# A change to a kernel

A Trainium2 kernel in raw Bass. Each change is traced through the code before it is run; then its result is given, and at the end why.

## The inputs

From the reference program:

~~~python
D_MODEL = 2048
BATCH = 1
SEQ = 512
DEPTH = 2
HEAD_DIM = 128
ROPE_DIM = HEAD_DIM // 4
ROPE_THETA = 500000.0
Q_BLOCK = 128
NSA_HEADS = 6
NSA_KV_HEADS = 2
NSA_GROUP = NSA_HEADS // NSA_KV_HEADS
CMP_LEN = 32
CMP_STRIDE = 16
SLC_LEN = 64
SLC_TOPK = 16
WINDOW = 512
FORCE_BONUS = 1.0e4
GDN_HEADS = 6
GDN_CONV = 4
GDN_CHUNK = 64
SB_HEADS = 4
NSA_W = NSA_HEADS * HEAD_DIM
KV_W = NSA_KV_HEADS * HEAD_DIM
GDN_W = GDN_HEADS * HEAD_DIM
SB_W = SB_HEADS * HEAD_DIM
MIX_W = NSA_W + GDN_W + SB_W
IN_SPLITS = (NSA_W, KV_W, KV_W, KV_W, KV_W, KV_W, KV_W, 3 * NSA_HEADS, NSA_W,
             3 * GDN_W, GDN_HEADS, GDN_HEADS, GDN_W,
             SB_W, SB_W, SB_W, SB_W)
IN_COLS = sum(IN_SPLITS)
DEEPNORM_ALPHA = (2 * DEPTH) ** 0.25
DEEPNORM_BETA = (8 * DEPTH) ** -0.25
LN_EPS = 1e-5
RMS_EPS = 1e-6
NEG_INF = -1e30
kernel_name = 'hybrid_nsa_gdn_stickbreak_trunk'
~~~

The reference program's inputs, by name, type and shape:

~~~text
x: float32 [1, 512, 2048]
c: float32 [1, 2048]
positions: int32 [1, 512]
w_mod: float32 [2, 2048, 6144]
b_mod: float32 [2, 6144]
w_in: float32 [2, 2048, 8222]
w_out: float32 [2, 2048, 2048]
ln_g: float32 [2, 2048]
ln_b: float32 [2, 2048]
cmp_pe_k: float32 [2, 32, 128]
cmp_pe_v: float32 [2, 32, 128]
cmp_w1_k: float32 [2, 4096, 128]
cmp_w2_k: float32 [2, 128, 128]
cmp_w1_v: float32 [2, 4096, 128]
cmp_w2_v: float32 [2, 128, 128]
gdn_conv_w: float32 [2, 4, 2304]
gdn_a_log: float32 [2, 6]
gdn_dt_bias: float32 [2, 6]
gdn_norm_g: float32 [2, 128]
~~~

## The kernel

This version passes the check below. Parts that the changes do not touch are left out, as marked.

~~~python
from contextlib import ExitStack
import numpy as np
import concourse.bass as bass
from concourse import mybir
F32 = mybir.dt.float32
F32R = mybir.dt.float32r
I32 = mybir.dt.int32
ALU = mybir.AluOpType
ACT = mybir.ActivationFunctionType
AX = mybir.AxisListType.X
P = 128
DEPTH, SEQ, DM, HD = 2, 512, 2048, 128
ROPE_HALF, ROPE_THETA = 16, 500000.0
KVH, GROUP, CMP_LEN, CMP_STRIDE = 2, 3, 32, 16
GDN_H, TAPS, CHUNK, HALF_C = 6, 4, 128, 64
SB_H = 4
NSA_H = KVH * GROUP
NSA_W, KV_W, GDN_W, SB_W = 6 * HD, 2 * HD, 6 * HD, 4 * HD
N_CMP = (SEQ - CMP_LEN) // CMP_STRIDE + 1
SCALE = HD ** -0.5
ALPHA = (2 * DEPTH) ** 0.25
LN_EPS, RMS_EPS, NEG = 1e-5, 1e-6, -1e30
WIDTHS = (NSA_W, KV_W, KV_W, KV_W, KV_W, KV_W, KV_W, 18, NSA_W, GDN_W, GDN_W, GDN_W, 6, 6, GDN_W,
          SB_W, SB_W, SB_W, SB_W)
STARTS = [0]
# ... lines 26 to 29 left out
KT = DM // P
TT = SEQ // P
NS = 4
HALF = 8 * P
N_SMALL = 30
MIX_T = (NSA_W + GDN_W + SB_W) // P
SMALL_HALVES = 4
def mixed(tiles, m_each, m_first=0):
    items, m = [], m_first
    for i, t in enumerate(tiles):
        for half in range(2):
            items.append(("C", t, half))
            items += [("M", m + j) for j in range(m_each)]
            m += m_each
    return items
def group_items(has_next):
    items = mixed((0, 1), 0) + [("D", i) for i in range(8)] + mixed(range(2, 8), 0)
    if not has_next:
        return items + mixed(range(8, 14), 0)
    return items + mixed((8, 9), 2) + mixed((10, 11), 2, 8) + mixed((12, 13), 4, 16)
LOT = 4
N_LOTS = GDN_H + SB_H
FIRST_TILE = mixed([0], 0)
GDN_ITEMS = mixed(range(LOT), 0)
SB_ITEMS = mixed(range(LOT), 1)
SB_2_ITEMS = mixed(range(2), 2)
SB_3_ITEMS = mixed(range(1), 0) + [("M", m) for m in range(8)]
GROUP_TILES = 14
LAYER_TILES = KVH * GROUP_TILES + (N_LOTS - 1) * LOT
OUT_HALVES = 2 * KT
LEVELS = (2, 4, 8, 16, 32)
# ... lines 61 to 76 left out
LAYOUTS = [layout(l < DEPTH - 1) for l in range(DEPTH)]
STREAM_AT = [sum(a["end"] - SMALL_HALVES for a in LAYOUTS[:l]) for l in range(DEPTH)]
HALVES_AT = [sum(a["end"] for a in LAYOUTS[:l]) for l in range(DEPTH)]
SPLITS = SMALL_HALVES + 2 * LAYER_TILES + OUT_HALVES
SMALL = {"w2": 2 * HD, "taps": TAPS * 18, "norm_g": 1, "pe": 2 * CMP_LEN,
         "dt_bias": GDN_H, "a_log": GDN_H, "ln_before": 2 * KT}
SMALL_AT, SMALL_W = {}, 0
# ... lines 84 to 86 left out
def constants():
# ... lines 88 to 100 left out
    for m in (1,) + LEVELS:
        lower = (row // (2 * m) == col // (2 * m)) & (row % (2 * m) >= m) & (col % (2 * m) < m)
        blocks[f"mergeT{m}"] = np.tile(lower.T[:HALF_C, :HALF_C], (2, 1))
# ... lines 104 to 115 left out
    misc[:2 * ROPE_HALF, 0] = np.tile(inv, 2)
# ... lines 117 to 122 left out
def build(nc, x, positions, c, b_mod, mod0, small_cols, stream, small, lns, const, out, where, layers=DEPTH):
    x_norm = nc.dram_tensor("x_norm", (TT, P, DM), F32, kind="Internal").ap()
    ctx = ExitStack()
    with ctx:
        def sb(name, shape, dt=F32):
            return ctx.enter_context(nc.sbuf_tensor(name, shape, dt))
# ... lines 129 to 161 left out
        def C(name, parts=P):
            at, n = where[name]
            return cst[0:parts, at:at + n]
        def small_part(name):
            at, n = SMALL_AT[name]
            return sm_all[:, at:at + n]
# ... lines 168 to 177 left out
        bank = [ctx.enter_context(nc.psum_tensor(f"bank{i}", [P, SEQ], F32)) for i in range(8)]
        PJ, SB_, TB, OB, MB = bank[0:2], bank[2:4], bank[4:6], bank[6], bank[7]
        XT = [bank[4], bank[5], bank[2], bank[3]]
        ODD = [bank[0], bank[1], bank[6], bank[7]]
        def A(i, parts=P):
            return arena[0:parts, i, :]
        def tiles(ap):
            return ap.rearrange("p (t n) -> p t n", t=TT)
        def over(ap, shape):
            return ap.broadcast_to(shape)
        BIG, NARROW, LOWER = (P, TT, P), (P, TT, HALF_C), (HALF_C, TT, HALF_C)
        NW = TT * HALF_C
        TOP, LOW = slice(0, HALF_C), slice(HALF_C, P)
        def narrow(ap):
            return ap[:, 0:NW].rearrange("p (t n) -> p t n", t=TT)
        def own(ap, half):
            at = (TOP, LOW)[half]
            return tiles(ap)[at, :, at]
        def cross(ap):
            return tiles(ap)[TOP, :, LOW]
# ... lines 198 to 207 left out
        def S(name):
            if name not in semaphores:
                semaphores[name] = ctx.enter_context(nc.semaphore(name))
            return semaphores[name]
        inv_both = A(11)
        inv_n, invT_n = narrow(A(11)), narrow(A(11)[:, NW:])
        lT_n = narrow(A(12))
        masked = [narrow(A(14)), narrow(A(14)[:, NW:])]
        lv_n = narrow(A(17))
        lastT = last_CT[:, :].rearrange("p (t n) -> p t n", t=TT)
        hid_tanh = A(16, N_CMP)[:, 0:2 * HD].rearrange("p (a n) -> p a n", a=2)
        CREDITS = {"mod_used": NS, "split_used": 2, "p_copied": 1, "rot_used": 1, "exp_done": 1,
# ... lines 220 to 226 left out
        def after(name, n):
            return n + CREDITS.get(name, 0)
# ... lines 229 to 233 left out
        def spread(n, weights):
            at = [round(n * sum(weights[:s]) / sum(weights)) for s in range(len(weights) + 1)]
            return [b - a for a, b in zip(at, at[1:])]
        N_LEVELS = len(LEVELS) + 1
        REC = 3 + 2 * N_LEVELS + 1
        GDN_STEPS = REC + 2 * TT + 1
        gdn_weights = [3] * 3 + [1.1] * (REC - 3) + [1.3] * (GDN_STEPS - REC)
        gdn_fill = spread(LOT * KT, gdn_weights)
        SB_STEPS = TT + 2
# ... lines 243 to 245 left out
        NSA_STEPS = 11
        nsa_fill = spread(2 * KT, [1, 2] + [1] * (NSA_STEPS - 2))
        MOD_STEPS = [{s: (s, s + 1) for s in range(8)}, {s: (8 + s, 9 + s) for s in range(8)},
                     {s: (16 + 2 * s, 18 + 2 * s) for s in range(8)}]
        def ended(fill, s):
            return range(sum(fill[:s]) // KT, sum(fill[:s + 1]) // KT)
        def parts(fill, s):
            a, b = sum(fill[:s]), sum(fill[:s + 1])
            spans = [(i, max(a - i * KT, 0), min(b - i * KT, KT)) for i in range(sum(fill) // KT)]
            return [x for x in spans if x[1] < x[2]]
        def tile_of_lot(l, n):
            return l * LAYER_TILES + KVH * GROUP_TILES + (n - 1) * LOT
        def split_of_group(l, g):
            return l * SPLITS + SMALL_HALVES + g * (2 * GROUP_TILES)
        def split_of_lot(l, n):
            return l * SPLITS + SMALL_HALVES + 2 * KVH * GROUP_TILES + (n - 1) * (2 * LOT)
        def turn_of_group(l, g):
            return (HALVES_AT[l] + LAYOUTS[l]["group"]) // NS + g * (LAYOUTS[l]["group_len"] // NS)
        def place(l, kind, p, more=0):
            at = HALVES_AT[l] + LAYOUTS[l][kind] + p
            return at % NS, at // NS + more
        turn_of_out = [(HALVES_AT[l] + LAYOUTS[l]["out"]) // NS for l in range(DEPTH)]
        sums_before = [2 + l + 2 * min(l, DEPTH - 1) for l in range(DEPTH)]
        @block.sync
        def _(sp):
            sp.dma_start(cst[:, :], const).then_inc(S("const_in"), 16)
# ... lines 272 to 287 left out
                def load(first, n):
                    with sp.Fori(0, n // NS) as n4:
                        for i in range(NS):
                            sp.wait_ge(S(f"raw_free{i}"), n4 + ((HALVES_AT[l] + first) // NS + 1))
                            sp.dma_start(ring[:, i, :], stream[bass.ds(
                                n4 * NS + (STREAM_AT[l] + first - SMALL_HALVES + i), 1)].rearrange(
                                    "a p n -> (a p) n")).then_inc(S(f"slot_in{i}"), 16)
# ... lines 295 to 308 left out
        def _(pe):
            mm, tr = pe.matmul, pe.transpose
            def each_tile(dst, lhs, rhs):
                for t in range(TT):
                    at = slice(t * P, (t + 1) * P)
                    last = mm(dst[:, at], lhs[:, at], rhs[:, at], start=True, stop=True)
                return last
            def each_block(dst, lhs, rhs):
                for t in range(TT):
                    for rows in (TOP, LOW):
                        last = mm(dst[rows, t, :], lhs[rows, t, :], rhs[rows, t, :], start=True, stop=True)
                return last
            def transposes(dst, src):
                for t in range(TT):
                    at = slice(t * P, (t + 1) * P)
                    last = tr(dst[:, at], src[:, at], ident)
                return last
# ... lines 326 to 338 left out
            def lot_products(l, h, fill, s):
                for i, k0, k1 in parts(fill, s):
                    column_tile(tile_of_lot(l, 1) + h * LOT + (i + 1), split_of_lot(l, 1) + h * (2 * LOT) + 2 * (i + 1),
                                (i + 1) % 2, k0, k1)
            def reduce_mod(sums, n):
                pe.wait_ge(S("mod_sum"), n)
                for k in range(KT):
                    last = mm(MB[:, k:k + 1], sums[:, k * P:(k + 1) * P], ones[:, 0:1], start=True, stop=True)
                last.then_inc(S("mod_done"), 1)
# ... lines 348 to 351 left out
            for l in range(layers):
# ... lines 353 to 388 left out
                with pe.Fori(0, KVH) as g:
                    G = l * KVH + g
                    def load_tile(tile, k0=0, k1=KT):
                        column_tile(l * LAYER_TILES + g * GROUP_TILES + tile,
                                    split_of_group(l, g) + 2 * tile, tile % 2, k0, k1)
                    def copied(tile):
                        pe.wait_ge(S("p_copied"), after("p_copied", l * LAYER_TILES + g * GROUP_TILES + tile + 1))
                    def compress(which):
                        pe.wait_ge(S("blocks_ready"), G * 2 + which + 1)
                        for q4 in range(4):
                            pe.wait_ge(S(f"slot_in{q4}"), (turn_of_group(l, g) + (which + 2)) * 16)
                            for i in range(CMP_LEN // 4):
                                t = q4 * (CMP_LEN // 4) + i
                                last = mm(TB[which][0:N_CMP, 0:HD], blocks_kv[which][:, t * N_CMP:(t + 1) * N_CMP],
                                          ring[:, q4, i * HD:(i + 1) * HD],
                                          start=(t == 0), stop=(t == CMP_LEN - 1))
                            last.then_inc(S(f"raw_free{q4}"), 1)
                    def rotate(j, x):
                        pe.wait_ge(S("rot_used"), after("rot_used", G * 6 + j))
                        mm(MB[0:32, 0:x.shape[1]], C("rot"), x, start=True, stop=True)\
                            .then_inc(S("rot_done"), 1)
# ... lines 410 to 439 left out
                    for r in range(GROUP):
                        H = G * GROUP + r
                        q = qT[r % 2]
                        for s in range(NSA_STEPS):
# ... lines 444 to 456 left out
                            if 1 <= s <= 8:
                                u = s - 1
                                i, keys, w = u % TT, (kS, kW)[u // TT], (u % TT + 1) * P
                                if u == 1:
                                    pe.wait_ge(S("cmp_scored"), H + 1)
                                pe.wait_ge(S("exp_done"), after("exp_done", H * 8 + max(u - 1, 0)))
                                mm(SB_[(u + 1) % 2][:, 0:w], q[:, w - P:w], keys[:, 0:w], start=True, stop=False)
                                mm(SB_[(u + 1) % 2][:, w - P:w], ident_r[:, :], causal_r[:, :],
# ... lines 465 to 477 left out
                            if 2 <= s <= 9:
                                u = s - 2
                                pe.wait_ge(S("pt_ready"), after("pt_ready", H * 8 + max(u - 1, 0)))
                                pe.wait_ge(S("probs"), H * 8 + u + 1)
                                for j in range(u % TT + 1):
                                    last = tr(TB[(u + 1) % 2][:, j * P:(j + 1) * P],
                                              prob[u % 2][:, j * P:(j + 1) * P], ident)
                                last.then_inc(S("pt_done"), 1)
                            if 3 <= s <= 10:
                                u = s - 3
                                i, vals = u % TT, (vS, vW)[u // TT]
                                pe.wait_ge(S("pt_ready"), after("pt_ready", H * 8 + u + 1))
                                for j in range(i + 1):
                                    last = mm(OB[:, i * P:(i + 1) * P], vals[:, j * P:(j + 1) * P],
                                              probT[u % 2][:, j * P:(j + 1) * P], start=False,
                                              stop=(j == i), skip_group_check=True)
                                last.then_inc(S("pv_done"), 1)
                    if l < DEPTH - 1:
                        reduce_mod(acc, g + (sums_before[l] + 1))
                def front(h, part):
                    F = l * GDN_H + h
                    if part == "norm_k":
                        pe.wait_ge(S("gdn_sq"), F * 2 + 1)
                        mm(MB[:, :], ones, A(2), start=True, stop=True).then_inc(S("gdn_norm"), 1)
                    if part == "norm_q":
                        pe.wait_ge(S("gdn_sq"), F * 2 + 2)
                        pe.wait_ge(S("gdn_rsqrt"), F * 2 + 1)
                        mm(MB[:, :], ones, A(3), start=True, stop=True).then_inc(S("gdn_norm"), 1)
                    if part == "decay":
                        pe.wait_ge(S("gdn_gsel"), F + 1)
                        mm(SB_[1][:, :], ones, A(12), start=True, stop=True).then_inc(S("gdn_gcb"), 1)
                def tail(h):
                    pe.wait_ge(S("gdn_osq"), l * GDN_H + h + 1)
                    mm(SB_[1][:, :], ones, A(13), start=True, stop=True).then_inc(S("gdn_no"), 1)
                def delta(h, first, last):
                    D = l * GDN_H + h
                    def ready(name):
                        pe.wait_ge(S(name), D + 1)
                    for s in range(GDN_STEPS):
                        lot_products(l, h, gdn_fill, s)
                        if s == 0:
                            ready("gdn_k")
                            pe.wait_ge(S("rec_state"), after("rec_state", D * 5))
                            each_tile(TB[1], A(0), A(0)).then_inc(S("gdn_kk"), 1)
                            ready("gdn_q")
                            each_tile(SB_[0], A(7), A(0)).then_inc(S("gdn_qk"), 1)
                            transposes(TB[0], A(0)).then_inc(S("gdn_kT"), 1)
                        if s == 1:
                            ready("gdn_egb")
                            ready("gdn_lower")
                            transposes(MB, A(3)).then_inc(S("gdn_lT"), 1)
                            if not first:
                                tail(h - 1)
                        if s == 2:
                            ready("gdn_lT_copied")
                            ready("gdn_intra")
                            transposes(MB, A(17)).then_inc(S("gdn_iT"), 1)
                        for v in range(len(LEVELS)):
                            if s == 3 + 2 * v:
                                pe.wait_ge(S("gdn_ct"), D * 5 + v + 1)
                                pe.wait_ge(S("gdn_T"), D * 6 + v + 1)
                                each_block(narrow(TB[1]), masked[v % 2], inv_n).then_inc(S("gdn_CT"), 1)
                            if s == 4 + 2 * v:
                                pe.wait_ge(S("gdn_lv"), D * 6 + v + 1)
                                each_block(narrow(SB_[0]), invT_n, lv_n)
                                each_block(narrow(SB_[0][:, NW:]), lv_n, invT_n).then_inc(S("gdn_TCT"), 1)
                                if v == 1:
                                    pe.wait_ge(S("y_ready"), after("y_ready", l * 16 + NSA_H + h))
                                    ready("gdn_v")
                                    transposes(OB, A(10)).then_inc(S("gdn_vT"), 1)
                        if s == REC - 3:
                            pe.wait_ge(S("gdn_T"), D * 6 + 6)
                            for t in range(TT):
                                made = mm(narrow(TB[1])[LOW, t, :], lastT[:, t, :], inv_n[TOP, t, :], start=True, stop=True)
                            made.then_inc(S("gdn_CT"), 1)
                        if s == REC - 2:
                            pe.wait_ge(S("gdn_lv"), D * 6 + 6)
                            pe.wait_ge(S("gdn_Tt"), D * 2 + 1)
                            for t in range(TT):
                                made = mm(narrow(SB_[0])[TOP, t, :], lv_n[LOW, t, :], own(inv_T, 1)[:, t, :],
                                          start=True, stop=True)
                            made.then_inc(S("gdn_TCT"), 1)
                        if s == REC - 1:
                            pe.wait_ge(S("gdn_Tt"), D * 2 + 2)
                            each_tile(TB[0], A(1), inv_T).then_inc(S("gdn_w"), 1)
                        if REC <= s < GDN_STEPS - 1:
                            i, second = (s - REC) // 2, (s - REC) % 2
                            at = slice(i * P, (i + 1) * P)
                            if not second:
                                mm(SB_[0][:, 0:HD], inv_T[:, at], A(8)[:, at], start=True, stop=False)
                                if i == 0:
                                    ready("gdn_w_copied")
                                    ready("gdn_qh")
                                    ready("gdn_i_copied")
                                pe.wait_ge(S("rec_state"), after("rec_state", D * 5 + i + 1))
                                mm(SB_[0][:, 0:HD], A(18)[:, at], state[:, :],
                                   start=False, stop=True).then_inc(S("rec_v"), 1)
                                mm(OB[:, at], state[:, :], A(6)[:, at], start=True, stop=False)
                                if not last:
                                    front(h + 1, ("norm_k", "decay", "norm_q", None)[i])
                            else:
                                pe.wait_ge(S("rec_vn"), after("rec_vn", D * 4 + i + 1))
                                mm(TB[i % 2][:, 0:HD], A(9)[:, at], vnew[:, i % 2, :],
                                   start=True, stop=True).then_inc(S("rec_kv"), 1)
                                made = mm(OB[:, at], vnew[:, i % 2, :], A(16)[:, at], start=False, stop=True)
                                if i == TT - 1:
                                    made.then_inc(S("gdn_o"), 1)
                        if s == GDN_STEPS - 1 and last:
                            tail(h)
                pe.wait_ge(S("y_ready"), after("y_ready", l * 16 + NSA_H))
                if l < DEPTH - 1:
                    pe.wait_ge(S("mod_copied"), 2 * l + 4)
                for part, k in (("norm_k", 0), ("decay", 6), ("norm_q", 12)):
                    column_tile(tile_of_lot(l, 1), split_of_lot(l, 1), 0, k, min(k + 6, KT))
                    front(0, part)
                for h in range(GDN_H):
                    delta(h, h == 0, h == GDN_H - 1)
                def stick(h, fill):
                    B = l * SB_H + h
                    for s in range(SB_STEPS):
                        if fill is sb_3_fill:
                            for i, k0, k1 in parts(fill, s):
                                column_tile(tile_of_lot(l, N_LOTS) - 1, split_of_lot(l, N_LOTS) - 2, 1, k0, k1)
                        else:
                            lot_products(l, h + GDN_H, fill, s)
                        if s == 0:
# ... lines 604 to 607 left out
                        if s < TT:
                            j = TT - 1 - s
                            w = SEQ - j * P
                            pe.wait_ge(S("lb_ready"), after("lb_ready", B * TT + max(s - 1, 0)))
                            mm(SB_[s % 2][:, 0:w], A(0)[:, j * P:(j + 1) * P], A(1)[:, j * P:],
                               start=True, stop=True).then_inc(S("sb_z"), 1)
# ... lines 614 to 640 left out
                def gate(first, end):
                    for n in range(first, end):
                        last = mm(ODD[n][:, :], ones, acc[:, n * SEQ:(n + 1) * SEQ], start=True, stop=True)
                    last.then_inc(S("gate_done"), 1)
# ... lines 645 to 671 left out
        def _(act):
            def fn(*args, **kw):
                made = act.activation(*args, **kw)
                act.drain()
                return made
            def copy_tile(split, dst, b):
                act.wait_ge(S("split_used"), after("split_used", split))
                fn(dst, PJ[b][:, :], ACT.Copy).then_inc(S("p_copied"), 1)
            def copy_lot(l, n, i):
                act.wait_ge(S(f"raw_used{i}"), after(f"raw_used{i}", l * N_LOTS + n))
                copy_tile(split_of_lot(l, n) + 2 * i + 2, raw[:, i, TAPS - 1:], i % 2)
            def copy_ended(l, h, fill, s):
                for i in ended(fill, s):
                    copy_lot(l, h + (1 if i < LOT - 1 else 2), (i + 1) % LOT)
            def start_sums(n, dst, l, part):
                act.wait_ge(S("acc_zero"), n)
                src = b_mod[l:l + 1, part * DM:(part + 1) * DM] if isinstance(part, int) else \
                    b_mod[l:l + 1, bass.ds(part * DM, DM)]
                act.dma_start(dst, src).then_inc(S("bmod_in"), 16)
# ... lines 691 to 696 left out
            for l in range(layers):
# ... lines 698 to 730 left out
                with act.Fori(0, KVH) as g:
                    G = l * KVH + g
                    if l < DEPTH - 1:
                        start_sums(g + (sums_before[l] + 1), acc[0:1, :], l + 1, g)
                    def copy_group(tile, dst):
                        copy_tile(split_of_group(l, g) + (2 * tile + 2), dst, tile % 2)
                    def copy_z(tile, H):
                        act.wait_ge(S("split_used"), after("split_used", split_of_group(l, g) + (2 * tile + 2)))
                        act.wait_ge(S("sz_ready"), after("sz_ready", H))
                        fn(z_raw, PJ[1][:, :], ACT.Copy)
                        fn(z_tanh, PJ[1][:, :], ACT.Tanh, scale=0.5)
                        act.drain().then_inc(S("p_copied"), 1)
                        act.sem_inc(S("z_tanh"), 1)
# ... lines 744 to 763 left out
                    for r in range(GROUP):
                        H = G * GROUP + r
                        for s in range(NSA_STEPS):
# ... lines 767 to 784 left out
                            if 2 <= s <= 9:
                                u = s - 2
                                w = (u % TT + 1) * P
                                act.wait_ge(S("pt_done"), H * 8 + u + 1)
                                act.wait_ge(S("pv_done"), after("pv_done", H * 8 + max(u - 1, 0)))
                                fn(probT[u % 2][:, 0:w], TB[(u + 1) % 2][:, 0:w], ACT.Copy)\
                                    .then_inc(S("pt_ready"), 1)
                start_sums(sums_before[l] + (3 if l < DEPTH - 1 else 1), acc[0:1, :], l, 2)
                def front(h, part):
                    F = l * GDN_H + h
                    if part == "tanh_k":
                        act.wait_ge(S("gdn_conv"), F * 3 + 1)
                        fn(A(2), A(0), ACT.Tanh, scale=0.5).then_inc(S("gdn_tanh"), 1)
                    if part == "tanh_q":
                        act.wait_ge(S("gdn_conv"), F * 3 + 2)
                        fn(A(3), A(7), ACT.Tanh, scale=0.5).then_inc(S("gdn_tanh"), 1)
                    if part == "square_k":
                        act.wait_ge(S("gdn_silu"), F * 2 + 1)
                        fn(A(2), A(0), ACT.Square).then_inc(S("gdn_sq"), 1)
                    if part == "square_q":
                        act.wait_ge(S("gdn_silu"), F * 2 + 2)
                        fn(A(3), A(7), ACT.Square).then_inc(S("gdn_sq"), 1)
                    if part == "norm_k":
                        act.preload_act_table_set("natural_log_exp_and_others")
                        act.wait_ge(S("gdn_norm"), F * 2 + 1)
                        fn(A(2), MB[:, :], ACT.Ln, scale=0.25, bias=tiny[:, 32:33])
                        fn(A(2), A(2), ACT.Exp, scale=-0.5, bias=tiny[:, 34:35]).then_inc(S("gdn_rsqrt"), 1)
                    if part == "norm_q":
                        act.wait_ge(S("gdn_norm"), F * 2 + 2)
                        fn(A(3), MB[:, :], ACT.Ln, scale=0.25, bias=tiny[:, 32:33])
                        fn(A(3), A(3), ACT.Exp, scale=-0.5, bias=tiny[:, 35:36]).then_inc(S("gdn_rsqrt"), 1)
                    if part == "decay":
                        act.wait_ge(S("gdn_d"), F + 1)
                        fn(A(5), A(5), ACT.Exp, scale=-1.0).then_inc(S("gdn_decay"), 1)
                def tail(h):
                    act.wait_ge(S("gdn_no"), l * GDN_H + h + 1)
                    fn(A(15), SB_[1][:, :], ACT.Ln, scale=1.0 / HD, bias=tiny[:, 32:33])
                    fn(A(15), A(15), ACT.Exp, scale=-0.5, bias=tiny[:, 34:35]).then_inc(S("gdn_ro"), 1)
                def delta(h, first, last):
                    D = l * GDN_H + h
                    def ready(name):
                        act.wait_ge(S(name), D + 1)
                    for s in range(GDN_STEPS):
# ... lines 828 to 846 left out
                        for v in range(N_LEVELS):
                            if s == 3 + 2 * v:
                                act.wait_ge(S("gdn_CT"), D * 6 + v + 1)
                                rows = slice(0, P) if v < N_LEVELS - 1 else LOW
                                fn(lv_n[rows], narrow(TB[1])[rows], ACT.Copy).then_inc(S("gdn_lv"), 1)
                                if v >= N_LEVELS - 2 and not last:
                                    front(h + 1, ("tanh_k", "tanh_q")[v - (N_LEVELS - 2)])
# ... lines 854 to 875 left out
                def stick(h, fill):
                    B = l * SB_H + h
                    last = fill is sb_3_fill
                    for s in range(SB_STEPS):
# ... lines 880 to 894 left out
                        if 1 <= s <= TT:
                            w = s * P
                            act.wait_ge(S("sb_arg"), B * TT + s)
                            act.wait_ge(S("sb_pv"), after("sb_pv", B * TT + max(s - 2, 0)))
                            fn(A(16 - s % 2)[:, 0:w], A(13 + (s - 1) % 2)[:, 0:w], ACT.Exp).then_inc(S("sb_exp"), 1)
                        if last and s >= 3:
# ... lines 901 to 938 left out
        def _(pool):
# ... lines 940 to 953 left out
            def ts(*args):
                pool.tensor_scalar(*args)
                pool.drain()
# ... lines 957 to 959 left out
            for i, phase in enumerate((np.pi / 2, 0.0)):
# ... lines 961 to 968 left out
                ts(r, r, float(phase), None, Ad)
                ts(r, r, 3.1415925, -3.1415925, ALU.min, ALU.max)
            pool.sem_inc(S("angles"), 1)
            def split(slot, turn, n, par, w=HALF):
                pool.wait_ge(S(f"slot_in{slot}"), turn * 16 + 16)
                pool.wait_ge(S("split_used"), n + 1)
                pool.tensor_copy(w_hi[:, par, 0:w], ring[:, slot, 0:w])
                pool.drain()
                for i in range(0, w, SEQ):
                    at = slice(i, min(i + SEQ, w))
                    pool.tensor_tensor(w_lo[:, par, at], ring[:, slot, at], w_hi[:, par, at].bitcast(F32),
                                       ALU.subtract)
                pool.drain().then_inc(S("split_ready"), 1)
                pool.sem_inc(S(f"raw_free{slot}"), 1)
            def split_items(items, l, kind, n, more=0):
                done = 0
                for p, item in enumerate(items):
                    if item[0] == "C":
                        slot, turn = place(l, kind, p, more)
                        split(slot, turn, n + done, done % 2)
                        done += 1
# ... lines 990 to 1013 left out
        def _(dve):
            def drained(op):
                def run(*args, **kw):
                    made = op(*args, **kw)
                    dve.drain()
                    return made
                return run
            tt, ts, stt, cp, reduce, reciprocal, bn_stats, bn_aggr, fill = map(drained, (
                dve.tensor_tensor, dve.tensor_scalar, dve.scalar_tensor_tensor, dve.tensor_copy,
                dve.tensor_reduce, dve.reciprocal, dve.bn_stats, dve.bn_aggr, dve.memset))
            M, Ad, Su, Mx = ALU.mult, ALU.add, ALU.subtract, ALU.max
            sync = dve.drain
            for sums in acc0:
                fill(sums, 0.0).then_inc(S("acc_zero"), 1)
# ... lines 1028 to 1034 left out
            def rope(j_count, x32, n, at):
                dve.wait_ge(S("rot_done"), j_count + 1)
                tt(rope_a[:, 0:n], MB[0:32, 0:n], rope_cs[:, 1, at], M).then_inc(S("rot_used"), 1)
                tt(rope_b[:, 0:n], x32, rope_cs[:, 0, at], M)
                tt(x32, rope_a[:, 0:n], rope_b[:, 0:n], Ad).then_inc(S("roped"), 1)
            for part in range(2):
                dve.wait_ge(S("bmod_in"), 32)
                with dve.Fori(0, KT // NS) as k4:
                    for i in range(NS):
                        dve.wait_ge(S(f"mod_in{i}"), (k4 + (part * (KT // NS) + 1)) * 16)
                        stt(acc0[part], mod_ring[:, i, :], cact[:, 1, bass.ds(k4 * NS + i, 1)], acc0[part], M, Ad)\
                            .then_inc(S("mod_used"), 1)
                sync().then_inc(S("mod_sum"), 1)
            for part in range(2):
                dve.wait_ge(S("mod_done"), part + 1)
                cp(modT[:, part, :], MB[:, 0:KT]).then_inc(S("mod_copied"), 1)
            def add_mod(m, items, l, kind, more=0, k_first=0):
                slot, turn = place(l, kind, items.index(("M", m)), more)
                part = acc[:, m % 2 * HALF:(m % 2 + 1) * HALF]
                dve.wait_ge(S(f"slot_in{slot}"), (turn + 1) * 16)
                k = slice(m // 2 + k_first, m // 2 + k_first + 1) if isinstance(k_first, int) else \
                    bass.ds(k_first + m // 2, 1)
                stt(part, ring[:, slot, :], cact[:, 1, k], part, M, Ad).then_inc(S(f"raw_free{slot}"), 1)
            for l in range(layers):
# ... lines 1059 to 1067 left out
                for k in range(KT + 2):
# ... lines 1069 to 1072 left out
                    if k >= 2:
                        j = k - 2
                        dve.wait_ge(S("h_hi_ready"), l * KT + j + 1)
                        tt(h_lo[:, j, :], A(16 + j % 4), h_hi[:, j, :].bitcast(F32), Su).then_inc(S("h_ready"), 1)
                dve.wait_ge(S("gates_tanh"), l + 1)
                small = MB[:, 0:TT * 32].rearrange("p (t n) -> p t n", t=TT)
# ... lines 1079 to 1092 left out
                cp(gc, SB_[0][:, 0:24])
                tt(A(18)[:, 160:184], SB_[0][:, 24:48], gc, Su)
                sync().then_inc(S("gc_ready"), 1)
                dve.wait_ge(S("gc_exp"), l + 1)
                tt(coef[:, 4, :, :].rearrange("p t h -> p (t h)"), coef[:, 1, :, :].rearrange("p t h -> p (t h)"),
                   A(18)[:, 128:152], M)
                sync().then_inc(S("coef_ready"), 1)
                if l:
                    dve.wait_ge(S("x_stored"), l * TT * 16)
                g_items = group_items(has_next)
                with dve.Fori(0, KVH) as g:
                    G = l * KVH + g
                    if has_next:
                        fill(acc[:, :], 0.0).then_inc(S("acc_zero"), 1)
                    def add_mods(m0, m1):
                        if has_next:
                            if m0 == 0:
                                dve.wait_ge(S("bmod_in"), (g + (sums_before[l] + 1)) * 16)
                            for m in range(m0, m1):
                                add_mod(m, g_items, l, "group", g * (LAYOUTS[l]["group_len"] // NS))
# ... lines 1113 to 1125 left out
                    for which in range(2):
                        cp(cmpb[:, 2 + which, 0:N_CMP], SB_[which][:, 0:N_CMP])
                    sync().then_inc(S("hidT_ready"), 1)
                    first = CMP_LEN - 1
                    rope(G * 6, cmpb[0:32, 0, 0:N_CMP], N_CMP, slice(first, first + (N_CMP - 1) * CMP_STRIDE + 1, CMP_STRIDE))
# ... lines 1131 to 1133 left out
                    def silu_z(H, dst):
                        dve.wait_ge(S("z_tanh"), H + 1)
                        stt(dst, z_tanh, 1.0, z_raw, Ad, M).then_inc(S("sz_ready"), 1)
                    silu_z(G * GROUP, szq[0])
                    for r in range(GROUP):
                        H = G * GROUP + r
                        for s in range(NSA_STEPS):
                            if s in MOD_STEPS[r]:
                                add_mods(*MOD_STEPS[r][s])
                            if s == 0:
# ... lines 1144 to 1149 left out
                                reduce(mx, cmp_s, AX, Mx)
                                tt(cmp_s, cmp_s, over(mx.unsqueeze(2), shape), Su).then_inc(S("cmp_scored2"), 1)
                                dve.wait_ge(S("cmp_exp"), H + 1)
                                tt(cmp_s, cmp_s, C("cmp_mul").rearrange("p (t n) -> p t n", t=TT), M)
# ... lines 1154 to 1178 left out
                    if has_next:
                        sync().then_inc(S("mod_sum"), 1)
                        dve.wait_ge(S("mod_done"), g + (sums_before[l] + 1))
                        cp(modT[:, bass.ds(g, 1), :].rearrange("p a n -> p (a n)"), MB[:, 0:KT])\
# ... lines 1183 to 1186 left out
                def conv(h, src, dst, part, first, end):
                    if first == 0:
                        dve.wait_ge(S("p_copied"), after("p_copied", tile_of_lot(l, h) + src + 1))
                    for k in range(first, end):
                        tap, x_ = conv_h[:, k, part:part + 1], raw[:, src, k:k + SEQ]
                        if k == 0:
                            ts(A(dst), x_, tap, None, M)
                        else:
                            stt(A(dst), x_, tap, A(dst), M, Ad)
                    if end == TAPS:
                        sync().then_inc(S("gdn_conv"), 1)
                        dve.sem_inc(S(f"raw_used{src}"), 1)
                def front(h, part):
                    F = l * GDN_H + h
                    if part == "conv_k0":
                        one_head = slice(h, h + 1)
                        cp(coef_h[:, :, :], coef[:, :, :, one_head].rearrange("p a t h -> p (a t) h").rearrange(
                            "p (a t) h -> p a (t h)", t=TT))
                        cp(conv_h[:, :, :].rearrange("p t x -> p (t x)"),
                           conv_heads[:, :, one_head].rearrange("p k h -> p (k h)"))
                        conv(h, 0, 0, 1, 0, 2)
                    if part == "conv_k1":
                        conv(h, 0, 0, 1, 2, TAPS)
                    if part == "conv_q0":
                        conv(h, 1, 7, 0, 0, 2)
                    if part == "conv_q1":
                        conv(h, 1, 7, 0, 2, TAPS)
                        tt(tiles(A(12)), over(C("cumul").unsqueeze(1), BIG), per_token(0), M).then_inc(S("gdn_gsel"), 1)
                    if part == "silu_k":
                        dve.wait_ge(S("gdn_tanh"), F * 2 + 1)
                        stt(A(0), A(2), 1.0, A(0), Ad, M).then_inc(S("gdn_silu"), 1)
                    if part == "silu_q":
                        dve.wait_ge(S("gdn_tanh"), F * 2 + 2)
                        stt(A(7), A(3), 1.0, A(7), Ad, M).then_inc(S("gdn_silu"), 1)
                        conv(h, 2, 10, 2, 0, 1)
                    if part == "conv_v":
                        conv(h, 2, 10, 2, 1, TAPS)
                        dve.wait_ge(S("gdn_rsqrt"), F * 2 + 1)
                        tt(A(0), A(0), A(2), M).then_inc(S("gdn_k"), 1)
                    if part == "decay":
                        dve.wait_ge(S("gdn_gcb"), F + 1)
                        tt(tiles(A(5)), tiles(SB_[1][:, :]), per_token(3), Su)
                        ts(A(5), A(5), 0.0, None, Mx).then_inc(S("gdn_d"), 1)
                    if part == "scale_q":
                        dve.wait_ge(S("gdn_rsqrt"), F * 2 + 2)
                        tt(A(7), A(7), A(3), M).then_inc(S("gdn_q"), 1)
                        dve.wait_ge(S("gdn_decay"), F + 1)
                        tt(tiles(A(2)), tiles(A(5)), per_token(1), M)
                        tt(tiles(A(17)), tiles(A(5)), over(C("incl").unsqueeze(1), BIG), M)
                def tail(h):
                    dve.wait_ge(S("gdn_ro"), l * GDN_H + h + 1)
                    tt(A(13), OB[:, :], A(15), M)
                    stt(yT[:, h + NSA_H, :], A(13), gnorm, A(19), M, M).then_inc(S("y_ready"), 1)
                def delta(h, first, last):
                    D = l * GDN_H + h
                    def ready(name):
                        dve.wait_ge(S(name), D + 1)
                    def mask(v):
                        m = ((1,) + LEVELS)[v]
                        return tt(masked[(v + 1) % 2], lT_n, over(C(f"mergeT{m}").unsqueeze(1), NARROW), M)
                    fill(state[:, :], 0.0)
                    sync().then_inc(S("rec_state"), 1)
                    ready("gdn_kk")
                    tt(A(3), TB[1][:, :], A(2), M).then_inc(S("gdn_lower"), 1)
                    for half in range(2):
                        rows = (TOP, LOW)[half]
                        dve.tensor_tensor(inv_n[rows], own(A(3), half),
                                          over(C("merge1_c")[rows].unsqueeze(1), LOWER), M)
                    sync()
                    tt(inv_n, over(C("ident_c").unsqueeze(1), NARROW), inv_n, Su)
                    ready("gdn_qk")
                    tt(A(17), SB_[0][:, :], A(17), M).then_inc(S("gdn_intra"), 1)
                    ready("gdn_lT_copied")
                    mask(1).then_inc(S("gdn_ct"), 1)
                    mask(0)
                    tt(invT_n, over(C("ident_c").unsqueeze(1), NARROW), masked[1], Su)
                    sync().then_inc(S("gdn_T"), 1)
                    for v in range(N_LEVELS):
                        if v < len(LEVELS) - 1:
                            mask(v + 2).then_inc(S("gdn_ct"), 1)
                        if v == 0:
                            ready("gdn_vtanh")
                            stt(A(10), A(5), 1.0, A(10), Ad, M).then_inc(S("gdn_v"), 1)
                            ready("gdn_egb")
                            tt(A(6), A(7), A(4), M).then_inc(S("gdn_qh"), 1)
                            if not first:
                                tail(h - 1)
                        if v == 1:
                            ready("gdn_kT")
                            tt(tiles(A(1)), tiles(TB[0][:, :]), per_token(4), M)
                            tt(tiles(A(9)), tiles(TB[0][:, :]), per_token(5), M)
                        if v == 2:
                            ready("gdn_vT")
                            tt(tiles(A(8)), tiles(OB[:, :]), per_token(2), M)
                        if v == 4:
                            ready("gdn_ztanh")
                            stt(A(19), A(18), 1.0, raw[:, 3, TAPS - 1:], Ad, M).then_inc(S("raw_used3"), 1)
                        if not last:
                            for part in ((), (), ("conv_k0",), ("conv_k1", "conv_q0"), ("conv_q1",), ("silu_k",))[v]:
                                front(h + 1, part)
                        dve.wait_ge(S("gdn_TCT"), D * 6 + v + 1)
                        if v < len(LEVELS) - 1:
                            tt(inv_both, inv_both, SB_[0][:, :], Su)
                            sync().then_inc(S("gdn_T"), 1)
                        elif v == len(LEVELS) - 1:
                            tt(inv_n, inv_n, narrow(SB_[0]), Su).then_inc(S("gdn_T"), 1)
                            for half in range(2):
                                rows = (TOP, LOW)[half]
                                dve.tensor_tensor(own(inv_T, half), invT_n[rows], narrow(SB_[0][:, NW:])[rows], Su)
                            sync().then_inc(S("gdn_Tt"), 1)
                        else:
                            ts(cross(inv_T), narrow(SB_[0])[TOP], -1.0, None, M).then_inc(S("gdn_Tt"), 1)
                    for i in range(TT):
                        dve.wait_ge(S("rec_kv"), D * 4 + i + 1)
                        end = (i + 1) * P - 1
                        stt(state[:, :], state[:, :], A(4)[:, end:end + 1], TB[i % 2][:, 0:HD], M, Ad)\
                            .then_inc(S("rec_state"), 1)
                        if not last:
                            front(h + 1, ("silu_q", "conv_v", "decay", "scale_q")[i])
                    if last:
                        tail(h)
                for part in ("conv_k0", "conv_k1", "conv_q0", "conv_q1", "silu_k", "silu_q", "conv_v", "decay", "scale_q"):
                    front(0, part)
                for h in range(GDN_H):
                    delta(h, h == 0, h == GDN_H - 1)
                def split_y(k):
                    dve.wait_ge(S("y_hi"), l * MIX_T + k + 1)
                    tt(h_lo[:, k, :], yT[:, k, :], h_hi[:, k, :].bitcast(F32), Su).then_inc(S("y_split"), 1)
                def stick(h, kind, items, first_k, more=0):
                    last = kind == "sb_3"
                    B = l * SB_H + h
                    for i in range(2):
                        dve.wait_ge(S("p_copied"), after("p_copied", tile_of_lot(l, GDN_H + h) + i + 1))
                        ts(A(i), raw[:, i, TAPS - 1:], (1.0, SCALE)[i], None, M).then_inc(S(f"raw_used{i}"), 1)
                    sync().then_inc(S("sb_qk"), 1)
                    dve.wait_ge(S("sb_vT"), B + 1)
                    cp(A(2), MB[:, :]).then_inc(S("sb_v"), 1)
                    dve.sem_inc(S("raw_used2"), 1)
                    def silu_of_z():
                        dve.wait_ge(S("sb_ztanh"), B + 1)
                        stt(A(3), A(4), 1.0, raw[:, 3, TAPS - 1:], Ad, M).then_inc(S("raw_used3"), 1)
                    if not last:
                        silu_of_z()
                    for s in range(TT + 1):
                        if s < TT:
                            for m in (2 * s, 2 * s + 1):
                                add_mod(m, items, l, kind, more, first_k)
                            if last and s == TT - 1:
                                dve.sem_inc(S("mod_sum"), 1)
                        if s < TT:
                            j, w = TT - 1 - s, (s + 1) * P
                            dve.wait_ge(S("sb_ln"), B * TT + s + 1)
                            stt(A(9 + j)[:, 0:w], SB_[s % 2][:, 0:w], 0.0, A(5 + s % 2)[:, 0:w], Mx, Ad)
                            tt(A(13 + s % 2)[:, 0:w], SB_[s % 2][:, 0:w], A(9 + j)[:, 0:w], Su)\
                                .then_inc(S("lb_ready"), 1)
                            tt(A(9 + j)[:, 0:P], A(9 + j)[:, 0:P], C("past"), M)
                            sync().then_inc(S("spm_ready"), 1)
                        if s >= 1:
                            w = s * P
                            lb = A(13 + (s - 1) % 2)[:, 0:w]
                            dve.wait_ge(S("sb_acc"), B * TT + s)
                            tt(lb, lb, TB[(s - 1) % 2][:, 0:w], Su).then_inc(S("sb_arg"), 1)
                            a = A(16 - s % 2)[:, 0:P]
                            dve.wait_ge(S("sb_exp"), after("sb_exp", B * TT + s))
# ... lines 1351 to 1368 left out
                for n in range(TT):
                    dve.wait_ge(S("gate_done"), 2 * l + 1 + n // 2)
                    ts(gateb[:, n * SEQ:(n + 1) * SEQ], ODD[n][:, :], 1.0, None, Ad)
                sync().then_inc(S("gate_ready"), 1)
                for n in range(TT):
                    outs, cols = (bank[2:6], ODD)[n % 2], slice(n * SEQ, (n + 1) * SEQ)
# ... lines 1375 to 1390 left out
                for t in range(TT):
                    bn_aggr(meanvar[:, t, :], stats[:, t, :, :])
                sync().then_inc(S("var_ready"), 1)
                dve.wait_ge(S("rstd_ready"), l + 1)
                stt(tiny[:, 36:40], meanvar[:, :, 0], -1.0, tiny[:, 20:24], M, M).then_inc(S("nmr_ready"), 1)
                if l < layers - 1:
                    for t in (2, 3):
                        x_ = xres[:, t, :]
                        ts(x_, x_, meanvar[:, t, 0:1], tiny[:, 20 + t:21 + t], Su, M).then_inc(S("norm_dve"), 1)
            dve.wait_ge(S("ln_in"), 16)
            for t in (1, 2, 3):
                x_ = xres[:, t, :]
                stt(x_, x_, meanvar[:, t, 0:1], ln_gb[:, 0, :], Su, M)
                stt(x_, x_, tiny[:, 20 + t:21 + t], ln_gb[:, 1, :], M, Ad).then_inc(S("dve_out"), 1)
def by_row_tiles(w):
    *lead, rows, n = w.shape
    return w.reshape(*lead, rows // P, P, n).swapaxes(-3, -2).reshape(*lead, P, rows // P * n)
def columns(w_in, start, i):
    return by_row_tiles(w_in[:, :, start + i * P:start + (i + 1) * P])
def halves(loads):
    return [loads[..., :HALF], loads[..., HALF:]]
def weight_stream(w_mod, w_in, w1_k, w1_v, w_out):
    loads = []
    def mod_half(l, part, m):
        return halves(w_mod[l, m // 2::KT, part * DM:(part + 1) * DM])[m % 2]
    def lot_tile(l, i):
        n, i = i // LOT + 1, i % LOT
        starts, h = ((C_GK, C_GQ, C_GV, C_GZ), n) if n < GDN_H else ((C_SK, C_SQ, C_SV, C_SZ), n - GDN_H)
        return halves(columns(w_in, starts[i], h)[l])
    def part(l, first, items, k_first=0):
        for item in items:
            loads.append(lot_tile(l, first + item[1])[item[2]] if item[0] == "C"
                         else mod_half(l, 2, item[1] + 2 * k_first))
# ... lines 1424 to 1448 left out
def small_weights(w2_k, w2_v, conv_w, norm_g, pe_k, pe_v, dt_bias, a_log, ln_g, ln_b):
    taps = conv_w.reshape(DEPTH, TAPS * 18, P).swapaxes(1, 2)
    rows = [np.broadcast_to(v[:, None, :], (DEPTH, P, GDN_H)) for v in (dt_bias, a_log)]
    before = [np.roll(v, 1, 0).reshape(DEPTH, KT, P).swapaxes(1, 2) for v in (ln_g, ln_b)]
    return np.concatenate([w2_k, w2_v, taps, norm_g[:, :, None],
                           pe_k.swapaxes(1, 2), pe_v.swapaxes(1, 2), *rows, *before], 2)
def small_columns(w_in):
    few = np.concatenate([w_in[:, :, C_NG:C_NG + 18], w_in[:, :, C_GB:C_GB + 2 * GDN_H]], 2)
    return by_row_tiles(few).reshape(DEPTH, P, SMALL_HALVES, 4 * N_SMALL).swapaxes(1, 2)
def kernel(x, c, positions, w_mod, b_mod, w_in, w_out, ln_g, ln_b, cmp_pe_k, cmp_pe_v, cmp_w1_k,
# ... lines 1459 to 1474 left out
    args = [nc.dram_tensor(n, a.shape, mybir.dt.from_np(a.dtype), kind="ExternalInput").ap()
            for n, a in arrays.items()]
    out = nc.dram_tensor("out_0", (1, SEQ, DM), F32, kind="ExternalOutput").ap()
# ... lines 1478 to 1481 left out
~~~

## The check

Each version is built for the chip and then run in the instruction-level simulator with its race detector on. The run must end, and the outputs must be finite and agree with the reference within bounds. A version can fail by a data race, a semaphore race, a deadlock, NaN or inf, wrong values, a read of memory that it has not written, or a refusal by the build. The simulator fills memory that was never written with NaN and refuses most reads of bytes that still belong to an earlier tile.

## Change 1, to the kernel above

~~~diff
--- before.py
+++ after.py
@@ -535,10 +535,11 @@
                         for v in range(len(LEVELS)):
                             if s == 3 + 2 * v:
                                 pe.wait_ge(S("gdn_ct"), D * 5 + v + 1)
-                                pe.wait_ge(S("gdn_T"), D * 6 + v + 1)
+                                pe.wait_ge(S("gdn_T"), D * 10 + max(2 * v, 1))
                                 each_block(narrow(TB[1]), masked[v % 2], inv_n).then_inc(S("gdn_CT"), 1)
                             if s == 4 + 2 * v:
                                 pe.wait_ge(S("gdn_lv"), D * 6 + v + 1)
+                                pe.wait_ge(S("gdn_T"), D * 10 + 2 * v + 1)
                                 each_block(narrow(SB_[0]), invT_n, lv_n)
                                 each_block(narrow(SB_[0][:, NW:]), lv_n, invT_n).then_inc(S("gdn_TCT"), 1)
                                 if v == 1:
@@ -546,7 +547,7 @@
                                     ready("gdn_v")
                                     transposes(OB, A(10)).then_inc(S("gdn_vT"), 1)
                         if s == REC - 3:
-                            pe.wait_ge(S("gdn_T"), D * 6 + 6)
+                            pe.wait_ge(S("gdn_T"), D * 10 + 10)
                             for t in range(TT):
                                 made = mm(narrow(TB[1])[LOW, t, :], lastT[:, t, :], inv_n[TOP, t, :], start=True, stop=True)
                             made.then_inc(S("gdn_CT"), 1)
@@ -1286,8 +1287,8 @@
                                 front(h + 1, part)
                         dve.wait_ge(S("gdn_TCT"), D * 6 + v + 1)
                         if v < len(LEVELS) - 1:
-                            tt(inv_both, inv_both, SB_[0][:, :], Su)
-                            sync().then_inc(S("gdn_T"), 1)
+                            tt(inv_n, inv_n, narrow(SB_[0]), Su).then_inc(S("gdn_T"), 1)
+                            tt(invT_n, invT_n, narrow(SB_[0][:, NW:]), Su).then_inc(S("gdn_T"), 1)
                         elif v == len(LEVELS) - 1:
                             tt(inv_n, inv_n, narrow(SB_[0]), Su).then_inc(S("gdn_T"), 1)
                             for half in range(2):
~~~

### Trace

1. The diff, hunk by hunk.
   - PE `delta`, `s == 3 + 2 * v`: the `gdn_T` threshold moves from `D * 6 + v + 1` to `D * 10 + max(2 * v, 1)`. This guards the read of `inv_n` and the write of TB[1] (bank 5).
   - PE, `s == 4 + 2 * v`: a new wait `gdn_T >= D * 10 + 2 * v + 1` stands before the reads of `invT_n` and `lv_n` and the writes of SB_[0] (bank 2).
   - PE, `s == REC - 3`: the threshold becomes `D * 10 + 10`.
   - DVE, `v < 4`: one subtraction over A(11) becomes two, over `inv_n` and `invT_n`, with one `gdn_T` increment each.

2. Do the increments per head make 10? `LEVELS` has 5 entries and `N_LEVELS` is 6. The `sync()` after `invT_n` is first built gives 1. Trips v=0..3 give 2 each, so 3, 5, 7, 9. Trip v=4 gives one on `inv_n`, so 10. Trip v=5 increments `gdn_Tt`, not `gdn_T`. The total is 10, and D=1 starts from 10. With D up to 11 the last value is 120. The printed stride matches.

3. Does each C product meet its `inv_n`? v=0 waits for 1, the initial pair. v=1 waits for 2, the `inv_n` update of DVE trip 0. v=2 waits for 4 (3+1), v=3 for 6, and v=4 for 8, the `inv_n` update of trip 3. At `REC - 3` = 13 the threshold 10 is the trip 4 update. Each value names the exact producer.

4. Does each second product meet its `invT_n`? The thresholds for v=0..4 are 1, 3, 5, 7, 9. Value 3 is the second increment of trip 0, and 9 is that of trip 3. Both halves of A(11) are then current.

5. Can PE write bank 2 while DVE still reads it? The early C product writes `narrow(TB[1])`, bank 5, while DVE may be reading `SB_[0][:, NW:]`, bank 2. The next bank 2 writes are `each_block(narrow(SB_[0]), invT_n, lv_n)`, and they stand behind the new wait. At v=1 that wait needs 3, which comes only after DVE finishes the right half. The collision rule for PSUM in the Trainium skill is by bank and quadrant, and the banks differ during the new overlap. `lot_products` in between is aimed at the projection tiles; `column_tile` is partly left out, and its products were not tied to `gdn_T` in the printed calls.

6. Is there a write-after-read on A(11)? DVE updates trip v only after `gdn_TCT >= D * 6 + v + 1`. PE issues C product v before that pair, and the Trainium skill's TensorE page says matmuls complete in program order. All readers of the old `inv_n` and `invT_n` are done. C product v+1 may overlap the `invT_n` write, but it reads only `inv_n`: columns 0..255 against 256..511.

7. Does the earlier `gdn_CT` expose something on ACT? ACT then copies TB[1] to `lv_n`, the first 256 columns of A(17). PE product v read `lv_n` before C product v+1 completed, so that read is over. The DVE instruction possibly in flight touches A(11) right and bank 2 only. At v=4 ACT also runs `tanh_k`, from A(0) to A(2), after `gdn_conv`; DVE's in-flight `invT_n` update uses neither. At v=5 the gate is still the trip 4 `inv_n` update. ACT lines 828 to 846 and 854 to 875 are left out and decide nothing here.

8. Can mask buffers be overwritten early? `mask(v + 2)` fills `masked[(v + 1) % 2]`. At v=1 it refills `masked[0]`, last read by C product 0, which finished before `gdn_TCT` 1. At v=3, `v < 4 - 0` fails for `v < len(LEVELS) - 1` = 4.

9. Correction to step 8: 3 < 4 holds, so trip 3 does run `mask(5)` into `masked[0]`, whose last reader was C product 2, closed by `gdn_TCT` 3. It is read at v=4. `gdn_ct` reaches 5, as PE expects.

10. Are the increments clean and the operands legal? `tt` emits the operation, then a drain, and returns the operation, so its increment fires on that instruction's completion; the second subtraction follows the drain. Both increments come from DVE in order, with no other printed increment. Each subtraction has one SBUF input, one PSUM input and fp32 output, all `[128, 4, 64]`. Both start at partition 0. The two views cover 256 + 256 = 512 columns, the old area, with the same element mapping.

11. Weighing: counts, values and banks agree throughout. The riskiest new access is the C product of trip v+1 beside DVE's `invT_n` update. It is closed by separate banks and column halves, and by `pe.wait_ge(S("gdn_T"), D * 10 + 2 * v + 1)` ahead of the bank 2 writes. The forecast is a pass.

Verdict before the run: it passes the check (chance of passing: 93 in 100).

### Result

The version passed the check. It also gave the right result on a Trainium2 chip.

## Why change 1 passed

A near version failed with a data race:

~~~text
PsumBankConflict: PSUM bank conflict (core 0): DVE READ(bank2) and the earlier PE WRITE(bank2) both use PSUM bank 2, partitions 0-31, and nothing orders them: the earlier instruction is PE instruction #2234 and engine DVE is only synchronized with PE instructions through #2227.
Prior Instruction I-2040 :  PE Matmult out=[dt.float32@bank2_set+448:[[512, 64], [1, 64]]] in=[dt.float32@arena_set+6080:[[10240, 64], [1, 64]], dt.float32@arena_set+8896:[[10240, 64], [1, 64]]] start_tensor_calc=True stop_tensor_calc=True tile_size=(64, 64) tile_position=(0, 0) 
[cut]
~~~

From that version to this one (the hunks that bear on the fault; one other is left out):

~~~diff
--- before.py
+++ after.py
@@ -536,10 +536,10 @@
                             if s == 3 + 2 * v:
                                 pe.wait_ge(S("gdn_ct"), D * 5 + v + 1)
-                                pe.wait_ge(S("gdn_T"), D * 11 + max(2 * v, 1))
+                                pe.wait_ge(S("gdn_T"), D * 10 + max(2 * v, 1))
                                 each_block(narrow(TB[1]), masked[v % 2], inv_n).then_inc(S("gdn_CT"), 1)
                             if s == 4 + 2 * v:
                                 pe.wait_ge(S("gdn_lv"), D * 6 + v + 1)
-                                pe.wait_ge(S("gdn_T"), D * 11 + 2 * v + 1)
-                                each_block(narrow(SB_[0]), invT_n, lv_n).then_inc(S("gdn_TCT"), 1)
+                                pe.wait_ge(S("gdn_T"), D * 10 + 2 * v + 1)
+                                each_block(narrow(SB_[0]), invT_n, lv_n)
                                 each_block(narrow(SB_[0][:, NW:]), lv_n, invT_n).then_inc(S("gdn_TCT"), 1)
                                 if v == 1:
@@ -1286,12 +1286,10 @@
                             for part in ((), (), ("conv_k0",), ("conv_k1", "conv_q0"), ("conv_q1",), ("silu_k",))[v]:
                                 front(h + 1, part)
-                        dve.wait_ge(S("gdn_TCT"), D * 11 + 2 * v + 1)
+                        dve.wait_ge(S("gdn_TCT"), D * 6 + v + 1)
                         if v < len(LEVELS) - 1:
                             tt(inv_n, inv_n, narrow(SB_[0]), Su).then_inc(S("gdn_T"), 1)
-                            dve.wait_ge(S("gdn_TCT"), D * 11 + 2 * v + 2)
                             tt(invT_n, invT_n, narrow(SB_[0][:, NW:]), Su).then_inc(S("gdn_T"), 1)
                         elif v == len(LEVELS) - 1:
                             tt(inv_n, inv_n, narrow(SB_[0]), Su).then_inc(S("gdn_T"), 1)
-                            dve.wait_ge(S("gdn_TCT"), D * 11 + 2 * v + 2)
                             for half in range(2):
                                 rows = (TOP, LOW)[half]
~~~

The easiest place to break is bank 2. `SB_[0]` is `bank[2]`, and both products of a level land there, in columns 0 to 255 and 256 to 511. This version increments `gdn_TCT` once, on the second `each_block(narrow(SB_[0][:, NW:]), lv_n, invT_n)`. DVE's `dve.wait_ge(S("gdn_TCT"), D * 6 + v + 1)` therefore covers both writes before either subtraction reads. In the other direction, `pe.wait_ge(S("gdn_T"), D * 10 + 2 * v + 1)` holds the next pair until `invT_n` is updated. The overlap that is gained has PE in bank 5 and DVE in bank 2.

The near version incremented after each block and let DVE read the left half at `D * 11 + 2 * v + 1`. Each `each_block` has 8 matmuls. DVE is synchronized with PE only through #2227, likely the end of the first block. The conflicting #2234 is then the seventh of the second, t=3, TOP. Its output `bank2_set+448` is 256 + 192, which agrees. Columns differ, but the bank and partitions 0-31 are shared. The deciding rule comes from the message and from the Trainium skill's PSUM page: access is guarded by bank and quadrant, not by address.

The trace in hindsight. The forecast was right. Step 5 decided it, with the bank split and the wait ahead of bank 2. Steps 2 to 4 recount correctly: 1 + 8 + 1 = 10 increments per head, 120 after twelve heads, and thresholds 1, 2, 4, 6, 8 and 1, 3, 5, 7, 9. Step 8 is false: "`v < 4 - 0` fails" at v=3, whereas 3 < 4 holds and `mask(5)` runs; step 9 corrects it. Step 5 left `column_tile` open, and step 7 set aside ACT lines that are left out; the result settles both for this version. The trace did not name the single `gdn_TCT` increment after both blocks as the protection for DVE's first read.

To carry over. When a PSUM consumer is split into halves for earlier release, check that every producer write to that bank and quadrant is complete before the first half is read, and that the next write waits for the last half's read; disjoint columns do not help.
